# A change to a kernel

A Trainium2 kernel in raw Bass. Each change is traced through the code before it is run; then its result is given, and at the end why.

## The inputs

From the reference program:

~~~python
D_MODEL = 1024
BATCH = 1
SEQ = 256
DEPTH = 2
HEAD_DIM = 64
N_DIFF_HEADS = 4
DIFF_V_DIM = 2 * HEAD_DIM
DIFF_QK = N_DIFF_HEADS * 2 * HEAD_DIM
DIFF_WIDTH = N_DIFF_HEADS * DIFF_V_DIM
N_FOX_HEADS = 8
FOX_WIDTH = N_FOX_HEADS * HEAD_DIM
N_BUCKETS = 32
MAX_DISTANCE = 128
Q_BLOCK = 128
N_KEYS = 128
N_EXPERTS = N_KEYS * N_KEYS
PEER_HEADS = 8
PEER_TOPK = 16
PEER_QDIM = 256
PEER_HALF = PEER_QDIM // 2
TOKEN_BLOCK = 128
EPS = 1e-6
IN_SIZES = (DIFF_QK, DIFF_QK, DIFF_WIDTH, FOX_WIDTH, FOX_WIDTH, FOX_WIDTH, N_FOX_HEADS, D_MODEL, D_MODEL)
IN_WIDTH = sum(IN_SIZES)
CTX_LEN = 256
GRID_W = 64
N_MOD = 9
D_FF = 2816
FNET_GROUPS = 4
FNET_GROUP_DIM = 128
FNET_DIM = FNET_GROUPS * FNET_GROUP_DIM
NA_HEADS = 8
NA_HEAD_DIM = 64
NA_DIM = NA_HEADS * NA_HEAD_DIM
NA_KH = 8
NA_KW = 16
AB_IN_DIM = FNET_DIM + 3 * NA_DIM
AB_OUT_DIM = FNET_DIM + NA_DIM
MLA_HEADS = 8
MLA_NOPE = 128
MLA_ROPE = 64
MLA_V = 128
MLA_Q_RANK = 384
MLA_KV_RANK = 128
ROPE_BASE = 10000.0
def setup_inputs(seed=0):
    out = dict(first_inputs(seed))
    for name, value in second_inputs(seed + 1).items():
        if name != "x":
            out[name + "_2"] = value
    return out
def setup_inputs(seed=0):
    import zlib
    import numpy as np
    out = dict(_drawn_inputs(seed))
    spreads = {}
    factors = {'b_forget': 2.676,
     'diff_subln_g': 4.432,
     'norm2_g': 6.366,
     'final_norm_g': 2.815,
     'norm_g_2': 8.0,
     'ab_rpb_2': 8.0,
     'mla_g_q_2': 8.0,
     'mla_g_kv_2': 26.296,
     'final_g_2': 7.883}
    for name, (base, spread) in spreads.items():
        noise = np.random.default_rng([zlib.crc32(name.encode()), seed]).standard_normal(out[name].shape)
        drawn = base * np.exp(spread * noise) if base else spread * noise
        out[name] = __import__('jax').numpy.asarray(drawn.astype(out[name].dtype))
    for name, factor in factors.items():
        out[name] = (out[name] * factor).astype(out[name].dtype)
    return out
~~~

## The kernel

This version passes the check below. Parts that the changes do not touch are left out, as marked.

~~~python
import math
from contextlib import ExitStack
import numpy as np
import concourse.bass as bass
from concourse import mybir
F32 = mybir.dt.float32
F32R = mybir.dt.float32r
U32 = mybir.dt.uint32
ALU = mybir.AluOpType
ACT = mybir.ActivationFunctionType
AX = mybir.AxisListType.X
P = 128
D = 1024
KD = D // P
S = 256
NB = S // P
DEPTH = 2
EPS = 1e-6
HD = 64
NH = 8
ND = 4
NKEYS = 128
TOPK = 16
PH = 8
SLOTS = PH * TOPK
DFF = 2816
KF = DFF // P
NMOD = 9
NEG = -1e30
RING = 8
UW = 1024
# ... lines 32 to 38 stand in the diff
    ENGINES = ("pe", "act", "dve", "pool", "sp")
    def __init__(self, sem):
        self.sem = {e: sem(f"{e}_done") for e in self.ENGINES}
        self.count = {e: 0 for e in self.ENGINES}
        self.work = {e: [] for e in self.ENGINES}
        self.seen = {e: {} for e in self.ENGINES}
    def wait(self, e, eng, tokens):
        for s, v in tokens:
            if self.seen[e].get(id(s), 0) < v:
                eng.wait_ge(s, v)
                self.seen[e][id(s)] = v
    def op(self, e, tokens, emit):
        self.count[e] += 1
        def run(eng):
            self.wait(e, eng, tokens)
            emit(eng).then_inc(self.sem[e], 1)
        self.work[e].append(run)
        return (self.sem[e], self.count[e])
    def many(self, e, tokens, emits):
        self.count[e] += 1
        def run(eng):
            self.wait(e, eng, tokens)
            for emit in emits:
                last = emit(eng)
            last.then_inc(self.sem[e], 1)
        self.work[e].append(run)
        return (self.sem[e], self.count[e])
    def part(self, e, tokens, run_part):
        def run(eng):
            self.wait(e, eng, tokens)
            run_part(eng)
        self.work[e].append(run)
# ... lines 71 to 78 left out
def turns(eng, n, body, head=0, tail=0, width=RING):
    for st in range(head):
        body(0, st)
    k = (n - head - tail) // width
    at = head
    if k >= 2:
        with eng.Fori(0, k) as i:
            for j in range(width):
                body(i, head + j)
        at = head + k * width
    for st in range(at, n):
        body(0, st)
class Steps:
    def __init__(self, steps):
        self.steps, self.live, self.result = steps, True, None
    def step(self):
        try:
            next(self.steps)
        except StopIteration as end:
            self.live, self.result = False, end.value
    def finish(self):
        while self.live:
            self.step()
        return self.result
def drain(steps):
    return Steps(steps).finish()
def program(nc, io, places):
    with ExitStack() as ctx:
        sem = lambda name: ctx.enter_context(nc.semaphore(name))
        q = Queues(sem)
        pe = lambda t, f: q.op("pe", t, f)
        act = lambda t, f: q.op("act", t, f)
        dve = lambda t, f: q.op("dve", t, f)
        pool = lambda t, f: q.op("pool", t, f)
        bank = [ctx.enter_context(nc.psum_tensor(f"bank{i}", [P, 512], F32)) for i in range(8)]
        def sb(stack, name, shape, dt=F32):
            return stack.enter_context(nc.sbuf_tensor(name, shape, dt))
        ring = sb(ctx, "ring", [P, RING, UW])
        slot_full = [sem(f"slot_full{i}") for i in range(RING)]
        unit_done = sem("unit_done")
        evac = sem("evac")
# ... lines 120 to 127 stand in the diff
        small = {}
        def load(name, stack=ctx):
            a = io[name]
            small[name] = sb(stack, name + "_sb", list(a.shape))
            return q.dma("act", [], small[name][:], a, loads)
        load("ident")
        load("half")
        for name in ("cond", "ada_b", "norm_g", "ones", "cdft", "tdft"):
            load(name)
        stat = sb(ctx, "stat", [P, 2, 16])
        attn_p = sb(ctx, "attn_p", [P, 2, 512])
        attn_pt = sb(ctx, "attn_pt", [P, 2, 512])
        bufs = dict(p=[attn_p[:, i, :] for i in range(2)], pt=[attn_pt[:, i, :] for i in range(2)], stat=stat)
        hT = sb(ctx, "hT", [P, KD, S])
        xc = sb(ctx, "xc", [P, KD, S])
        ctxK = sb(ctx, "ctxK", [P, 4, S])
        ctxV = sb(ctx, "ctxV", [P, NB, 512])
        gs = sb(ctx, "gs", [P, 2, 512])
        rs = sb(ctx, "rs", [P, 2, 512])
# ... lines 147 to 152 stand in the diff
        loaded = q.dma("act", [], x[:], io["x"], loads)
        for name in ("causal", "norm1_g", "norm2_g", "final_norm_g", "subln_g", "lam", "b_forget",
                     "tri", "pick", "relb", "w_ff", "keysT", "iota16"):
            loaded = load(name, block1)
        ident = small["ident"]
        def stream(sp):
            u0 = 0
            for start, n in segments:
                def step(i, st, start=start, u0=u0):
                    u = u0 + st
                    if u >= RING:
                        sp.wait_ge(unit_done, i * RING + (u - RING + 1))
                    sp.dma_start(ring[:, u % RING, :], io["stream"][i * RING + start + st]
                                 ).then_inc(slot_full[u % RING], 16)
                turns(sp, n, step, head=0 if u0 else RING)
                u0 += n
        q.part("sp", [], stream)
        def unit_wait(eng, u0, i, st):
            u = u0 + st
            eng.wait_ge(slot_full[u % RING], (i + (u // RING + 1)) * 16)
            return ring[:, u % RING, :]
        def project(after, n, mms, evacs, dve_evac=False):
# ... lines 175 to 177 left out
            def pe_part(eng):
                def step(i, st):
                    w = unit_wait(eng, u0, i, st)
                    eng.wait_ge(evac, i * RING + max(0, e0 + st - 3))
                    out = bank[st % 4]
                    for cols, terms in mms(w, st):
                        for t, (lhsT, rhs) in enumerate(terms):
                            last = eng.matmul(out[:, cols], lhsT, rhs, start=(t == 0), stop=(t == len(terms) - 1))
                    last.then_inc(unit_done, 1)
                turns(eng, n, step, head=4 if n >= 4 else 0)
            q.part("pe", after, pe_part)
            def out_part(eng):
                def step(i, st):
                    eng.wait_ge(unit_done, i * RING + (u0 + st + 1))
                    evacs(eng, bank[st % 4], i * RING + st).then_inc(evac, 1)
# ... lines 193 to 195 left out
        def two_heads(e, bk, dst, t, first, T):
            for m in range(2):
                last = e.activation(dst[:, first + 2 * t + m, 0:T], bk[:, 0:T], ACT.Copy, scale=small["half"][:, m:m + 1])
            return last
        def feature_major(w, actT, cols, kt=KD, first=0):
            return [(slice(0, cols.stop - cols.start),
                     [(w[:, (first + k) * P:(first + k + 1) * P], actT[:, k, cols]) for k in range(kt)])]
        def token_major(after, n, act_of, width, kpu, blocks):
            u0 = state["unit"]
            state["unit"] += n
            def pe_part(eng):
                for st in range(n):
                    w = unit_wait(eng, u0, 0, st)
                    for kk in range(kpu):
                        k = st * kpu + kk
                        for b in range(blocks):
                            for c in range(width // 512):
                                last = eng.matmul(bank[b * (width // 512) + c][:, :], act_of(k, b),
                                                  w[:, kk * width + c * 512:kk * width + (c + 1) * 512],
                                                  start=(k == 0), stop=(k == n * kpu - 1))
                    last.then_inc(unit_done, 1)
            q.part("pe", after, pe_part)
            return [(unit_done, u0 + n)]
        def unit_mm(tokens, mms):
            u0 = state["unit"]
            state["unit"] += 1
            def part(eng):
                w = unit_wait(eng, u0, 0, 0)
                for o, a, b, first, last_ in mms(w):
                    last = eng.matmul(o, a, b, start=first, stop=last_)
                last.then_inc(unit_done, 1)
            q.part("pe", tokens, part)
            return (unit_done, u0 + 1)
# ... lines 229 to 275 left out
        def finish(hist, n):
            h = hist[n]
            old = hist[n - 2] if n >= 2 else None
            job, pr, pt, tb, ob, nt = h["job"], h["pr"], h["pt"], h["tb"], h["ob"], h["nt"]
            h["tr"] = q.many("pe", h["wt"] + ([old["copy"]] if old else []), [
                (lambda e, c=c: e.transpose(tb[:, c * P:(c + 1) * P], pr[:, c * P:(c + 1) * P], ident[:]))
                for c in range(nt)])
            h["copy"] = act([h["tr"]] + ([old["pv"]] if old else []),
                            lambda e: e.activation(pt[:, 0:nt * P], tb[:, 0:nt * P], ACT.Copy))
            mm = []
            for orow, terms in job["values"](pt):
                for t, (lhsT, rhs) in enumerate(terms):
                    mm.append(lambda e, o=ob[orow, 0:P], a=lhsT, b=rhs, s=(t == 0), z=(t == len(terms) - 1):
                              e.matmul(o, a, b, start=s, stop=z))
            h["pv"] = q.many("pe", [h["copy"]] + ([old["out"]] if old else []), mm)
            h["out"] = job["out"]([h["pv"]], ob)
# ... lines 292 to 298 left out
        qkT = sb(block1, "qkT", [P, 24, S])
# ... lines 300 to 305 left out
        cand = sb(block1, "cand", [P, 2, TOPK * TOPK])
        scores = [qkT[:, 16:24, :].rearrange("p a (b n) -> p (a b) n", n=NKEYS),
# ... lines 308 to 314 left out
        topv = sb(block1, "topv", [P, 2 * PH, TOPK])
        topi = sb(block1, "topi", [P, 2 * PH, TOPK], U32)
        topf = sb(block1, "topf", [P, 2 * PH, TOPK])
        bestv = sb(block1, "bestv", [P, PH, TOPK])
        besti = sb(block1, "besti", [P, PH, TOPK], U32)
# ... lines 320 to 328 left out
        def norm_tokens(after, g, out_tok=None, outT=hT, cols=0):
# ... lines 330 to 334 left out
            ends = []
# ... lines 336 to 356 left out
        def layer_one(layer, after):
            L = layer
# ... lines 359 to 370 left out
            allT = slice(0, S)
            qd = project(h, 8, lambda w, t: feature_major(w, hT, allT),
# ... lines 373 to 437 left out
            at = drain(attention(ready, jobs, bufs))
# ... lines 439 to 457 left out
            def merge_pe(eng):
                for st in range(KD):
                    w = unit_wait(eng, u0, 0, st)
                    eng.wait_ge(evac, e0 + st - 3)
                    for j, src in enumerate((dT, fT1)):
                        for k in range(ND):
                            last = eng.matmul(bank[st % 4][:, j * S:(j + 1) * S], w[:, (j * ND + k) * P:(j * ND + k + 1) * P],
                                              src[:, k, :], start=(k == 0), stop=(k == ND - 1))
                    last.then_inc(unit_done, 1)
            q.part("pe", dd + at, merge_pe)
            tok = dd + at
            for st in range(KD):
                bk = bank[st % 4]
                m1 = dve(tok + [(unit_done, u0 + st + 1)], lambda e, st=st, bk=bk: e.tensor_tensor(
                    mergedT[:, st, :], bk[:, 0:S], gateT[:, st, :], ALU.mult))
                m2 = dve([], lambda e, st=st, bk=bk: e.tensor_tensor(
                    sq[:, 0, (st % 2) * S:(st % 2 + 1) * S], bk[:, S:2 * S], gateT[:, KD + st, :], ALU.mult))
                q.part("dve", [m1, m2], lambda e, st=st: e.tensor_tensor(
                    mergedT[:, st, :], mergedT[:, st, :], sq[:, 0, (st % 2) * S:(st % 2 + 1) * S], ALU.add).then_inc(evac, 1))
            od = token_major([(evac, e0 + KD)], KD, lambda k, b: mergedT[:, k, b * P:(b + 1) * P], D, 1, NB)
            xe = []
            for b in range(NB):
                for c in range(2):
# ... lines 481 to 506 stand in the diff
            down = up.down()
            gather(L, 1, d1 + first, 0, up.groups, beside=up)
            last = gather(L, 1, [], up.groups, SLOTS // GROUP - up.groups)
            ctx_done = residuals(down, 0, 2 * L, [CTX])
            return last + [ctx_done]
        def chain(a, b, pause):
            a, b, n = Steps(a), Steps(b), 0
            while a.live or b.live:
                if a.live:
                    a.step()
                if b.live and n >= pause:
                    b.step()
                n += 1
                yield
            return a.result, b.result
        def top16(src, vals, ids, after):
            a = dve(after, lambda e: e.max(out=vals[:, 0:8], in_=src))
            i = dve([a], lambda e: e.max_index(out=ids[:, 0:8], in_max=vals[:, 0:8], in_values=src))
# ... lines 525 to 546 stand in the diff
            oh = scores[b].rearrange("p a n -> p (a n)").rearrange("p (h s j) -> p h s j", h=PH, s=TOPK)
            t3 = topf[:, :, :].rearrange("p (h two) j -> p h two j", two=2)
            for half in range(2):
                sel = bf2[:, half].unsqueeze(3).to_broadcast([P, PH, TOPK, TOPK])
                io4 = small["iota16"][:, :].unsqueeze(1).unsqueeze(1).to_broadcast([P, PH, TOPK, TOPK])
                src = t3[:, :, half, :].unsqueeze(2).to_broadcast([P, PH, TOPK, TOPK])
                c = dve([a, f], lambda e, sel=sel, io4=io4: e.tensor_tensor(oh, sel, io4, ALU.is_equal))
                c = dve([c], lambda e, src=src: e.tensor_tensor(oh, oh, src, ALU.mult))
                a = dve([c], lambda e, half=half: e.tensor_reduce(bf2[:, half], oh, AX, ALU.add))
            ex = expf[:, b, :].rearrange("p (h s) -> p h s", h=PH)
            a = dve([a], lambda e: e.scalar_tensor_tensor(out=ex, in0=bf2[:, 0], scalar=float(NKEYS), in1=bf2[:, 1],
                                                          op0=ALU.mult, op1=ALU.add))
            gt = gates[:, b, :].rearrange("p (h s) -> p h s", h=PH)
            c = dve([g], lambda e: e.tensor_tensor(gt, bestv[:], bestv[:, :, 0:1].to_broadcast([P, PH, TOPK]), ALU.subtract))
            c = act([c], lambda e: e.activation(gates[:, b, :], gates[:, b, :], ACT.Exp))
            c = dve([c], lambda e: e.tensor_reduce(gsum[:], gt, AX, ALU.add))
            c = dve([c], lambda e: e.reciprocal(gsum[:], gsum[:]))
            c = dve([c], lambda e: e.tensor_tensor(gt, gt, gsum[:].unsqueeze(2).to_broadcast([P, PH, TOPK]), ALU.mult))
            return [a, c]
        row_full = [sem(f"row_full{i}") for i in range(GROUP)]
        rows_used, g_idx, g_gel, g_wts, g_iss = (sem(n) for n in (
# ... lines 568 to 570 left out
        def gather(L, b, after, first, n, beside=None, side=None):
# ... lines 572 to 577 left out
            def pool_part(eng):
                def step(i, g):
                    eng.wait_ge(g_idx, i * 2 + (g0 + g + 1))
                    for t, tab in enumerate((io[f"expert_u{L}"], io[f"expert_v{L}"])):
                        for s in range(GROUP):
                            used(eng, i, g, (t - 1) * GROUP + s + 1)
                            eng.sem_inc(g_iss, 1)
                            eng.indirect_dma_start(
                                out=gring[:, s, :], out_offset=None, in_=tab,
                                in_offset=bass.IndirectOffsetOnAxis(ap=idx[:, (first + g) % 2, s:s + 1], axis=0)
                            ).then_inc(row_full[s], 16)
                turns(eng, n, step, head=1 if n % 2 else 2, width=2)
            q.part("pool", after, pool_part)
            def take(eng, i, g):
                used(eng, i, g - 1, 0)
                eng.activation(idx[:, (first + g) % 2, :], expf[:, b, bass.ds(i * (2 * GROUP) + (first + g) * GROUP, GROUP)],
                               ACT.Copy).then_inc(g_idx, 1)
# ... lines 595 to 603 left out
            def dve_step(eng, i, g):
# ... lines 605 to 616 left out
                for s in range(GROUP):
                    eng.wait_ge(row_full[s], i * 64 + (2 * (g0 + g) + 2) * 16)
                    used(eng, i, g, GROUP + s)
                    eng.scalar_tensor_tensor(out=x[:, b, :], in0=gring[:, s, :], scalar=wts[:, s:s + 1],
                                             in1=x[:, b, :], op0=ALU.mult, op1=ALU.add).then_inc(rows_used, 1)
# ... lines 622 to 634 left out
        LAT, CTX = 0, 1
# ... lines 636 to 647 left out
        def mod_norm(after, L, j, streams, out):
            ends, low = [], []
# ... lines 650 to 675 left out
        class FfnUp:
            def __init__(self, after, h, f):
                self.h, self.f = h, f
                self.u0, self.e0, self.h0 = state["unit"], state["evac"], state["half"]
                state["unit"] += 3 * KF
                state["evac"] += KF
                state["half"] += KF
                self.groups = KF // 2
                q.part("pe", after, self.pe)
            def place(self, st):
                return bank[(st // 2) % 4][:, (st % 2) * S:(st % 2 + 1) * S]
            def pe(self, eng):
                def step(i, st):
                    w = unit_wait(eng, self.u0, i, st)
                    if st % 2 == 0:
                        eng.wait_ge(evac, i * (RING // 2) + (self.e0 + max(0, st // 2 - 3)))
                    for k in range(KD):
                        last = eng.matmul(self.place(st), w[:, k * P:(k + 1) * P], self.h[:, k, :],
                                          start=(k == 0), stop=(k == KD - 1))
                    last.then_inc(unit_done, 1)
                turns(eng, 2 * KF, step, head=4)
            def act(self, eng, i, g):
                for m in (2 * g, 2 * g + 1):
                    eng.wait_ge(unit_done, i * RING + (self.u0 + 2 * m + 2))
                    eng.wait_ge(evac, i * (RING // 2) + (self.e0 + max(0, m - 1)))
                    eng.activation(gs[:, m % 2, 0:S], self.place(2 * m), ACT.Silu).then_inc(half_done, 1)
            def dve(self, eng, i, g):
                for m in (2 * g, 2 * g + 1):
                    eng.wait_ge(half_done, i * (RING // 2) + (self.h0 + m + 1))
                    eng.tensor_tensor(self.f[:, i * (RING // 2) + m, :], gs[:, m % 2, 0:S], self.place(2 * m + 1),
                                      ALU.mult).then_inc(evac, 1)
            def down(self):
                d0 = self.u0 + 2 * KF
                def part(eng):
                    def step(i, st):
                        w = unit_wait(eng, d0, i, st)
                        for m in range(KD):
                            last = eng.matmul(bank[m][:, 0:S], w[:, m * P:(m + 1) * P], self.f[:, i * RING + st, :],
                                              start=(st == 0), stop=(isinstance(i, int) and st == KF - 1))
                        last.then_inc(unit_done, 1)
                    turns(eng, KF, step, head=3, tail=3)
                q.part("pe", [(evac, self.e0 + KF), (half_done, self.h0 + KF)], part)
                return [(unit_done, d0 + KF)]
        def split_high(eng, u0, s0, i, st):
            w = unit_wait(eng, u0, i, st)
            eng.wait_ge(unit_done, i * RING + (u0 + st - SPLIT + 1))
            eng.activation(wr[:, (s0 + st) % SPLIT, :], w, ACT.Copy).then_inc(w_high, 1)
        def split_low(eng, u0, s0, i, st):
            eng.wait_ge(w_high, i * RING + (s0 + st + 1))
# ... lines 725 to 730 left out
        def ffn(after, L, j, streams):
            T = S * len(streams)
# ... lines 733 to 744 left out
            def pe_up(eng):
                def step(i, st):
                    eng.wait_ge(w_low, i * RING + (s0 + st + 1))
                    if st % 2 == 0:
                        eng.wait_ge(evac, i * (RING // 2) + (e0 + max(0, st // 2 - deep + 1)))
                    sl = (s0 + st) % SPLIT
                    for k in range(KD):
                        ks = slice(k * P, (k + 1) * P)
                        last = three(eng, place(st), wr[:, sl, ks], wl[:, sl, ks], hr[:, k, 0:T], hl[:, k, 0:T],
                                     k == 0, k == KD - 1)
                    last.then_inc(unit_done, 1)
                turns(eng, 2 * KF, step, head=4)
            def act_up(eng):
                split_high(eng, u0, s0, 0, 0)
                split_high(eng, u0, s0, 0, 1)
                def step(i, m):
                    if m < KF - 1:
                        split_high(eng, u0, s0, i, 2 * m + 2)
                        split_high(eng, u0, s0, i, 2 * m + 3)
                    eng.wait_ge(unit_done, i * RING + (u0 + 2 * m + (2 if T == S else 1)))
                    eng.wait_ge(evac, i * (RING // 2) + (e0 + max(0, m - 1)))
                    eng.activation(gs[:, m % 2, 0:T], place(2 * m), ACT.Silu).then_inc(half_done, 1)
                turns(eng, KF, step, head=2, tail=1, width=RING // 2)
            def dve_up(eng):
                split_low(eng, u0, s0, 0, 0)
                split_low(eng, u0, s0, 0, 1)
                def step(i, m):
                    if m < KF - 1:
                        split_low(eng, u0, s0, i, 2 * m + 2)
                        split_low(eng, u0, s0, i, 2 * m + 3)
                    eng.wait_ge(unit_done, i * RING + (u0 + 2 * m + 2))
                    eng.wait_ge(half_done, i * (RING // 2) + (h0 + m + 1))
                    eng.tensor_tensor(fT[:, i * (RING // 2) + m, 0:T], gs[:, m % 2, 0:T], place(2 * m + 1),
                                      ALU.mult).then_inc(evac, 1)
# ... lines 779 to 783 left out
            def act_down(eng):
                def step(i, st):
                    split_high(eng, d0, t0, i, st)
                    if st == 0:
                        eng.wait_ge(evac, e0 + KF)
                    eng.wait_ge(unit_done, i * RING + (d0 + st - 1))
                    eng.activation(fr[:, st % 2, 0:T], fT[:, i * RING + st, 0:T], ACT.Copy).then_inc(f_high, 1)
                turns(eng, KF, step)
            def dve_down(eng):
                def step(i, st):
                    split_low(eng, d0, t0, i, st)
                    eng.wait_ge(f_high, i * RING + (f0 + st + 1))
                    eng.tensor_tensor(fl_[:, st % 2, 0:T], fT[:, i * RING + st, 0:T], fr[:, st % 2, 0:T],
                                      ALU.subtract).then_inc(f_low, 1)
                turns(eng, KF, step)
            def pe_down(eng):
                def step(i, st):
                    eng.wait_ge(w_low, i * RING + (t0 + st + 1))
                    eng.wait_ge(f_low, i * RING + (f0 + st + 1))
                    sl = (t0 + st) % SPLIT
                    for m in range(KD):
                        ms = slice(m * P, (m + 1) * P)
                        last = three(eng, bank[m][:, 0:T], wr[:, sl, ms], wl[:, sl, ms], fr[:, st % 2, 0:T],
                                     fl_[:, st % 2, 0:T], st == 0, isinstance(i, int) and st == KF - 1)
                    last.then_inc(unit_done, 1)
                turns(eng, KF, step, head=3, tail=3)
            q.part("act", [], act_down)
            q.part("dve", [(evac, e0 + KF)], dve_down)
# ... lines 812 to 852 stand in the diff
            for st in range(KD):
                t = unit_mm(after, lambda w, st=st: [(bank[st][:, 0:T], w[:, k * P:(k + 1) * P], src(k), k == 0, k == KD - 1)
                                                     for k in range(KD)])
                r = residual(after + [t], L, 1, streams, st, bank[st])
                yield
            return [r]
        def mixer_ab(after, s, h, f, y, bias_ready=[]):
            n = mod_norm(after, 0, 1, [s], h)
            kt = ctxK if s == CTX else f[:, 12:16, :]
            vt = ctxV if s == CTX else f[:, 16:20, :].rearrange("p (b c) t -> p b (c t)", b=NB)
            yield
            ev, tiles = [], []
            for t in range(12):
                m = unit_mm(n + ev[t - 4:t - 3] if t >= 4 else n, lambda w, t=t: [
                    (bank[t % 4][:, 0:S], w[:, k * P:(k + 1) * P], h[:, k, 0:S], k == 0, k == KD - 1) for k in range(KD)])
                bk = bank[t % 4][:, 0:S]
                if t < 4:
                    ev.append(act([m], lambda e, t=t, bk=bk: e.activation(f[:, t, :], bk, ACT.Copy)))
                elif t < 8:
                    for head in range(2):
                        e_ = act([m], lambda e, t=t, bk=bk, head=head: e.activation(
# ... lines 874 to 888 left out
            for g in range(4):
                bk, bo, buf = bank[g % 2], bank[2 + g % 2], attn_p[:, g % 2, :]
# ... lines 891 to 927 left out
        def mixer_mla(after):
# ... lines 929 to 952 left out
            def kpart(eng):
                w = unit_wait(eng, u0, 0, 0)
                for hh in range(KD):
                    last = eng.matmul(bank[hh][:, :], w[:, hh * P:(hh + 1) * P], ckv, start=True, stop=True)
                last.then_inc(unit_done, 1)
# ... lines 958 to 961 left out
            def vpart(eng):
                w = unit_wait(eng, u0, 0, 1)
                for b in range(4):
                    for c in range(2):
                        last = eng.matmul(bank[2 * b + c][:, :], ckv[:, b * P:(b + 1) * P], w[:, c * 512:(c + 1) * 512],
                                          start=True, stop=True)
                last.then_inc(unit_done, 1)
# ... lines 969 to 974 left out
            ends = []
# ... lines 976 to 994 left out
            at = drain(attention(ends + ve + ke, jobs, bufs))
            return drain(back(at, 1, [LAT], lambda k: attn_o[:, k, :]))
        done = [loaded]
        for layer in range(DEPTH):
            done = layer_one(layer, done)
# ... lines 1000 to 1003 left out
        loads2 = [sem("loads2"), 0]
# ... lines 1005 to 1021 left out
        done = ffn(h, 0, 0, [LAT])
        bias_load = q.dma("act", done + [l2], small["na_bias"][:], io["na_bias"], [sem("bias_load"), 0])
        done = drain(mixer_ab(done, LAT, hT_one, mT_one, hT_one, [bias_load]))
        done = ffn(done, 0, 2, [LAT])
        done = ffn(done, 1, 0, [LAT, CTX])
        done = mixer_mla(done)
        done = ffn(done, 1, 2, [LAT])
# ... lines 1029 to 1032 left out
        stored = [sem("stored"), 0]
# ... lines 1034 to 1037 left out
        for name, deco in (("sp", block.sync), ("pe", block.tensor), ("act", block.scalar),
                           ("dve", block.vector), ("pool", block.gpsimd)):
            @deco
            def _(eng, name=name):
                for run in q.work[name]:
                    run(eng)
def _tiles(w):
    K, M = w.shape
    return w.reshape(K // P, P, M // P, P).transpose(2, 1, 0, 3).reshape(M // P, P, K)
def _rows(w, kpu=1):
    K, N = w.shape
    return w.reshape(K // P // kpu, kpu, P, N).transpose(0, 2, 1, 3).reshape(-1, P, kpu * N)
# ... lines 1050 to 1053 left out
def _bucket(dist):
    n = np.maximum(dist, 0)
    nf = np.maximum(n, 1).astype(np.float32)
    large = 16 + (np.log(nf / np.float32(16)) / np.float32(math.log(8)) * np.float32(16)).astype(np.int32)
    return np.where(n < 16, n, np.minimum(large, 31))
def _layout(v):
    f = np.float32
    runs = {}
    for L in range(DEPTH):
        w = v["w_in"][L]
        dq, dk, dv, fq, fk, fv = (w[:, i * 512:(i + 1) * 512] for i in range(6))
        g = w[:, 3080:]
        runs[f"one{L}"] = [_tiles(dq), _tiles(fq), _tiles(dk), _tiles(fk), _tiles(g),
# ... lines 1067 to 1073 stand in the diff
    ab = v["ab_w_in_2"][0]
    runs["ab"] = [_tiles(ab[:, 0:1536]), _rows(ab[:, 1536:], 2), _tiles(v["ab_w_out_2"][0])]
    wi = v["mla_w_in_2"][0]
    uq = v["mla_w_uq_2"][0].reshape(384, 8, 192)
    wr = np.concatenate([uq[:, :, 128:], np.zeros((384, 8, HD), f)], 2)
    uq = np.concatenate([uq[:, :, :128].reshape(384, 1024), wr.reshape(384, 1024)], 1)
    uq = _tiles(uq).reshape(8, 2, P, 384).transpose(0, 2, 1, 3).reshape(8, P, 768)
    uq = np.concatenate([uq, np.zeros((8, P, UW - 768), f)], 2)
    runs["mla"] = [_tiles(np.concatenate([wi, wi[:, 512:]], 1)), uq,
                   v["mla_w_uk_2"][0][None], v["mla_w_uv_2"][0][None], _tiles(v["mla_w_o_2"][0])]
    places, at = {}, 0
    for name, parts in runs.items():
# ... lines 1086 to 1088 left out
    io = {"stream": np.concatenate([a for parts in runs.values() for a in parts], 0)}
    io["x"] = v["x"][0].reshape(NB, P, D).transpose(1, 0, 2)
    io["half"] = np.kron(np.eye(2), np.full((HD, 1), HD ** -0.5)).astype(f)
    io["ident"] = np.eye(P, dtype=f)
# ... lines 1093 to 1109 left out
    for L in range(DEPTH):
# ... lines 1111 to 1147 left out
def kernel(**inputs):
# ... lines 1149 to 1152 left out
    io = {n: nc.dram_tensor("in_" + n, a.shape, F32, kind="ExternalInput").ap() for n, a in arrays.items()}
    io["out"] = nc.dram_tensor("out_0", (P, KD, S), F32, kind="ExternalOutput").ap()
# ... lines 1155 to 1158 left out
~~~

## The check

Each version is built for the chip and then run in the instruction-level simulator with its race detector on. The run must end, and the outputs must be finite and agree with the reference within bounds. A version can fail by a data race, a semaphore race, a deadlock, NaN or inf, wrong values, a read of memory that it has not written, or a refusal by the build. The simulator fills memory that was never written with NaN and refuses most reads of bytes that still belong to an earlier tile.

## Change 1, to the kernel above

~~~diff
--- before.py
+++ after.py
@@ -32,7 +32,7 @@
 SPLIT = 4
 GROUP = 8
 GBUF = 4
-ORDER = ("one0", "ada0", "ada1", "ffn00", "one1", "ab", "ffn01", "ffn00", "ab", "ffn01", "ffn10", "mla", "ffn11")
+ORDER = ("one0", "ada0", "ffn00", "one1", "ada1", "ab", "ffn01", "ffn00", "ab", "ffn01", "ffn10", "mla", "ffn11")
 def lam_init(layer):
     return 0.8 - 0.6 * math.exp(-0.3 * layer)
 class Queues:
@@ -120,8 +120,10 @@
         w_high = sem("w_high")
         w_low = sem("w_low")
         f_high, f_low = sem("f_high"), sem("f_low")
+        mod_taken = sem("mod_taken")
+        mod_turned = sem("mod_turned")
         half_done = sem("half_done")
-        state = dict(unit=0, evac=0, half=0, split=0, fsplit=0)
+        state = dict(mod=0, unit=0, evac=0, half=0, split=0, fsplit=0)
         segments = [places[name] for name in ORDER]
         n_units = sum(n for _, n in segments)
         loads = [sem("loads"), 0]
@@ -147,6 +149,7 @@
         mods = sb(ctx, "mods", [P, DEPTH, NMOD * KD, 2])
         gA = sb(ctx, "gA", [P, DEPTH, 3, KD, 2])
         cond = sb(ctx, "cond_s", [P, KD, 2])
+        mod_row = sb(ctx, "mod_row", [2, D])
         q.dma("act", [], xc[:], io["ctxT"], loads)
         block1 = ExitStack()
         x = sb(block1, "x", [P, NB, D])
@@ -481,26 +484,31 @@
                     xs = x[:, b, c * 512:(c + 1) * 512]
                     xe.append(dve(od, lambda e, xs=xs, b=b, c=c: e.tensor_tensor(xs, bank[2 * b + c][:], xs, ALU.add)))
             h = norm_tokens(xe, small["norm2_g"][:, L], out_tok=t_tok)
-            qd = project(h, 16, lambda w, t: feature_major(w, hT, allT),
-                         lambda e, b, t: e.activation(qkT[:, t, :], b[:, 0:S], ACT.Copy))
-            last_block = qd + h
-            sc_all = []
-            for b in range(NB):
-                for j in range(4):
-                    m = q.many("pe", last_block, [
-                        (lambda e, c=c, j=j, b=b: e.matmul(bank[4 * b + j][:, c * P:(c + 1) * P],
-                                                           qkT[:, 4 * j + c, b * P:(b + 1) * P],
-                                                           small["keysT"][:, L, (4 * j + c) % 2, :], start=True, stop=True))
-                        for c in range(4)])
-                    sc_all.append(act([m], lambda e, b=b, j=j: e.activation(
-                        scores[b][:, 4 * j:4 * j + 4, :], bank[4 * b + j][:, :].rearrange("p (c n) -> p c n", c=4),
-                        ACT.Copy)))
-            done = drain(route(0, sc_all))
-            if L == 0:
-                ada = modulation_mm([loaded, cs] + sc_all)
-                side = Steps(chain(route(1, []), context_before_first_ffn(ada), pause=12))
-            else:
-                side = Steps(chain(route(1, []), mixer_ctx(), pause=0))
+            ev, sc0, tops = [], [], []
+            def scores_of(b, h, bk, after):
+                m = q.many("pe", after, [
+                    (lambda e, c=c: e.matmul(bk[:, c * P:(c + 1) * P], qkT[:, 2 * h + c, b * P:(b + 1) * P],
+                                             small["keysT"][:, L, c, :], start=True, stop=True)) for c in range(2)])
+                return act([m], lambda e: e.activation(
+                    scores[b][:, 2 * h:2 * h + 2, :], bk[:, 0:S].rearrange("p (c n) -> p c n", c=2), ACT.Copy))
+            for hh in range(PH + 1):
+                if hh < PH:
+                    for t in (2 * hh, 2 * hh + 1):
+                        bk = bank[t % 4][:, 0:S]
+                        m = unit_mm(h + ev[t - 4:t - 3] if t >= 4 else h, lambda w, bk=bk: [
+                            (bk, w[:, k * P:(k + 1) * P], hT[:, k, :], k == 0, k == KD - 1) for k in range(KD)])
+                        ev.append(act([m], lambda e, t=t, bk=bk: e.activation(qkT[:, t, :], bk, ACT.Copy)))
+                if hh:
+                    sc0.append(scores_of(0, hh - 1, bank[4 + hh % 2], ev[2 * hh - 1:2 * hh] + sc0[-2:-1]))
+                    tops.append(route_head(0, hh - 1, [sc0[-1]]))
+            sc1 = [scores_of(1, hh, bank[6 + hh % 2], h + ev[-1:]) if hh < 2 else None for hh in range(2)]
+            for hh in range(2, PH):
+                sc1.append(scores_of(1, hh, bank[6 + hh % 2], [sc1[hh - 2]]))
+            ada = Modulation(L, [loaded, cs] + sc1)
+            for j in range(4):
+                ada.take(j)
+            done = route_end(0, tops[-1])
+            side = Steps(chain(route(1, [sc1[-1]], ada), context_before_ffn(ada) if L == 0 else mixer_ctx(ada), pause=10 * (L == 0)))
             first = gather(L, 0, done, 0, SLOTS // GROUP, side=side)
             d1, ctx_ready = side.finish()
             up = FfnUp(ctx_ready, hT, qkT)
@@ -525,22 +533,23 @@
             m = dve([i], lambda e: e.match_replace(out=src, in_to_replace=vals[:, 0:8], in_values=src, imm_value=-3e38))
             a = dve([m], lambda e: e.max(out=vals[:, 8:16], in_=src))
             return dve([a], lambda e: e.max_index(out=ids[:, 8:16], in_max=vals[:, 8:16], in_values=src))
-        def route(b, after):
-            ends = []
-            for hp in range(2 * PH):
-                ends = [top16(scores[b][:, hp, :], topv[:, hp, :], topi[:, hp, :], after)]
-                after = []
-                if hp % 2:
-                    yield
-            f = dve(ends, lambda e: e.tensor_copy(topf[:], topi[:]))
+        def route_head(b, h, after):
+            for hp in (2 * h, 2 * h + 1):
+                e = top16(scores[b][:, hp, :], topv[:, hp, :], topi[:, hp, :], after)
+            c3 = cand[:, h % 2, :].rearrange("p (i j) -> p i j", i=TOPK)
+            v1 = topv[:, 2 * h, :].unsqueeze(2).to_broadcast([P, TOPK, TOPK])
+            v2 = topv[:, 2 * h + 1, :].unsqueeze(1).to_broadcast([P, TOPK, TOPK])
+            c = dve([e], lambda e: e.tensor_tensor(c3, v1, v2, ALU.add))
+            return top16(cand[:, h % 2, :], bestv[:, h, :], besti[:, h, :], [c])
+        def route(b, after, ada):
             for h in range(PH):
-                c3 = cand[:, h % 2, :].rearrange("p (i j) -> p i j", i=TOPK)
-                v1 = topv[:, 2 * h, :].unsqueeze(2).to_broadcast([P, TOPK, TOPK])
-                v2 = topv[:, 2 * h + 1, :].unsqueeze(1).to_broadcast([P, TOPK, TOPK])
-                c = dve(ends, lambda e, c3=c3, v1=v1, v2=v2: e.tensor_tensor(c3, v1, v2, ALU.add))
-                g = top16(cand[:, h % 2, :], bestv[:, h, :], besti[:, h, :], [c])
-                if h % 2:
-                    yield
+                g = route_head(b, h, after)
+                if h < 5:
+                    ada.take(4 + h)
+                yield
+            return route_end(b, g)
+        def route_end(b, g):
+            f = dve([g], lambda e: e.tensor_copy(topf[:], topi[:]))
             a = dve([g], lambda e: e.tensor_scalar(bi2[:, 0], besti[:], 4, None, ALU.logical_shift_right))
             c = dve([g], lambda e: e.tensor_scalar(bi2[:, 1], besti[:], 15, None, ALU.bitwise_and))
             a = dve([a, c], lambda e: e.tensor_copy(bf2[:], bi2[:]))
@@ -812,41 +821,61 @@
             q.part("pe", [(evac, e0 + KF), (half_done, h0 + KF)], pe_down)
             return [residuals([(unit_done, d0 + KF)] + hh, L, j, streams)]
         cs = act([loaded], lambda e: e.activation(cond[:], small["cond"][:], ACT.Silu))
-        def modulation_mm(after):
-            n = DEPTH * NMOD * KD
-            u0 = state["unit"]
-            state["unit"] += n
-            def part(eng):
-                def step(i, st):
-                    w = unit_wait(eng, u0, i, st)
-                    for k in range(KD):
-                        last = eng.matmul(bank[0][:, bass.ds(i * (2 * RING) + 2 * st, 2)], w[:, k * P:(k + 1) * P],
-                                          cond[:, k, :], start=(k == 0), stop=(k == KD - 1))
-                    last.then_inc(unit_done, 1)
-                turns(eng, n, step)
-            q.part("pe", after, part)
-            return [(unit_done, u0 + n)]
-        def modulation(after):
-            n = NMOD * KD
-            for L in range(DEPTH):
-                a = dve(after, lambda e, L=L: e.tensor_tensor(
-                    mods[:, L], bank[0][:, 2 * n * L:2 * n * (L + 1)].rearrange("p (n s) -> p n s", s=2),
+        class Modulation:
+            def __init__(self, L, after):
+                self.L, self.u0, self.r0 = L, state["unit"], state["mod"]
+                state["unit"] += NMOD * KD
+                state["mod"] += NMOD
+                def part(eng):
+                    def vector(i, j):
+                        eng.wait_ge(mod_taken, i + (self.r0 + j))
+                        for k in range(KD):
+                            w = unit_wait(eng, self.u0, i, j * KD + k)
+                            for c in range(2):
+                                last = eng.matmul(bank[c][0:2, :], cond[:, k, :], w[:, c * 512:(c + 1) * 512],
+                                                  start=(k == 0), stop=(k == KD - 1))
+                            last.then_inc(unit_done, 1)
+                        eng.wait_ge(mod_taken, i + (self.r0 + j + 1))
+                        for k in range(KD):
+                            last = eng.matmul(bank[3][:, bass.ds(i * (2 * KD) + (2 * KD) * j + 2 * k, 2)],
+                                              mod_row[:, k * P:(k + 1) * P], ident[0:2, 0:2], start=True, stop=True)
+                        last.then_inc(mod_turned, 1)
+                    vector(0, 0)
+                    with eng.Fori(0, NMOD - 1) as i:
+                        vector(i, 1)
+                q.part("pe", after, part)
+            def take(self, j):
+                def part(eng):
+                    eng.wait_ge(unit_done, self.u0 + (j + 1) * KD)
+                    if self.r0 + j:
+                        eng.wait_ge(mod_turned, self.r0 + j)
+                    eng.activation(mod_row[:, 0:512], bank[0][0:2, :], ACT.Copy)
+                    eng.activation(mod_row[:, 512:1024], bank[1][0:2, :], ACT.Copy).then_inc(mod_taken, 1)
+                q.part("act", [], part)
+            def finish(self):
+                L, n = self.L, NMOD * KD
+                a = dve([(mod_turned, self.r0 + NMOD)], lambda e: e.tensor_tensor(
+                    mods[:, L], bank[3][:, 0:2 * n].rearrange("p (n s) -> p n s", s=2),
                     small["ada_b"][:, L, :].unsqueeze(2).to_broadcast([P, n, 2]), ALU.add))
                 for j in range(3):
-                    b = dve([a], lambda e, j=j, L=L: e.tensor_scalar(gA[:, L, j], mods[:, L, (3 * j + 1) * KD:(3 * j + 2) * KD, :],
-                                                                    1.0, None, ALU.add))
-                    r = dve([b], lambda e, j=j, L=L: e.tensor_tensor(
+                    b = dve([a], lambda e, j=j: e.tensor_scalar(gA[:, L, j], mods[:, L, (3 * j + 1) * KD:(3 * j + 2) * KD, :],
+                                                                1.0, None, ALU.add))
+                    r = dve([b], lambda e, j=j: e.tensor_tensor(
                         gA[:, L, j], gA[:, L, j], small["norm_g"][:, L, j, :].unsqueeze(2).to_broadcast([P, KD, 2]), ALU.mult))
                     if j != 1:
                         gate = mods[:, L, (3 * j + 2) * KD:(3 * j + 3) * KD, :]
                         r = dve([a], lambda e, gate=gate: e.tensor_scalar(gate, gate, 0.5, None, ALU.mult))
-            return [r]
-        def context_before_first_ffn(ada):
-            m = modulation(ada)
+                return [r]
+        def context_before_ffn(ada):
+            m = ada.finish()
             yield
             return mod_norm(m, 0, 0, [CTX], hT)
-        def mixer_ctx():
-            r = yield from mixer_ab([], CTX, hT, qkT, hT)
+        def mixer_ctx(ada):
+            for _ in range(5):
+                yield
+            m = ada.finish()
+            yield
+            r = yield from mixer_ab(m, CTX, hT, qkT, hT)
             return mod_norm(r, 0, 2, [CTX], hT)
         def back(after, L, streams, src):
             T = S * len(streams)
@@ -1067,7 +1096,7 @@
                            _rows(np.concatenate([dv, fv], 1)),
                            np.concatenate([_tiles(v["w_diff_o"][L]), _tiles(v["w_fox_o"][L])], 2),
                            _rows(v["w_out"][L]), _tiles(v["w_query"][L])]
-        runs[f"ada{L}"] = [_tiles(v["ada_w_2"][L])]
+        runs[f"ada{L}"] = [_rows(v["ada_w_2"][L][:, j * D:(j + 1) * D]) for j in range(NMOD)]
         for j in range(2):
             gu = np.stack([_tiles(v["ffn_w_gate_2"][L, j]), _tiles(v["ffn_w_up_2"][L, j])], 1)
             runs[f"ffn{L}{j}"] = [gu.reshape(2 * KF, P, UW), _rows(v["ffn_w_down_2"][L, j])]
~~~

### Trace

1. The diff by hunk.
   - ORDER: `ada1` moves to sit between `one1` and `ab`.
   - Two semaphores, `mod_taken` and `mod_turned`, and a counter `state["mod"]`.
   - `mod_row` [2, 1024] fp32 in SBUF.
   - `layer_one`: the query projection becomes 16 `unit_mm` on banks 0-3. Block-0 scores go per head through banks 4/5, and block-1 scores through 6/7. `Modulation(L, ...)` runs once per layer, with `take(0..3)` before `route_end(0)`.
   - `route` splits into `route_head`, `route` and `route_end`.
   - `modulation_mm`/`modulation` become class `Modulation` (banks 0, 1, 3), and the context generators change.
   - `_layout`: ada units become row blocks, nine vectors of eight units.

2. Does the stream order match PE consumption? For L=0, trace order allocates the one0 units (the last 16 are the queries, t = 0..15), then 72 for `Modulation`, then 66 for `FfnUp`. ORDER has one0, ada0, ffn00. For L=1 it is one1, 72, then the ab units (`mixer_ab` is entered only after `ada.finish()`), then ffn01. ORDER has one1, ada1, ab, ffn01. `_rows` of a 1024x1024 slice gives 8 units and nine slices give 72, the same number as before. The orders agree.

3. Query loop, bank reuse. Trips t=0..3 wait on `h`. At t=4 the wait is `ev[0:1]`, the evacuation of bank 0, and t=15 waits ev[11], which evacuated bank 3. `evac` is no longer advanced by these tiles, and `project`'s bookkeeping goes with it, so `FfnUp.e0 = state["evac"]` stays equal to the real count. `unit_mm` still increments `unit_done` once per unit.

4. Scores of block 0. At hh=1, head 0 reads qkT tiles 0,1 after `ev[1:2]`, into bank 5. At hh=2, `sc0[-2:-1]` of a one-item list is empty, and bank 4 is fresh. At hh=3 it yields sc0[0], the reader of bank 5. At hh=8, head 7 waits ev[15] and sc0[5] (hh=6, bank 4). `keysT[:, L, c]` equals the old `(4*j+c) % 2` because tile 2h+c has parity c. scores[0] is qkT[:,16:24], disjoint from tiles 0..15, so early score writes cannot overwrite queries.

5. Scores of block 1. Heads 0 and 1 wait on `h + ev[-1:]`, and head 2 on sc1[0], the reader of bank 6. Could `route_end(0)` now overwrite something that these PE reads still need, since it waits for head 7 of block 0 only? It writes topf, bi2, bf2, scores[0], expf, gates and gsum. Some of those allocations are in lines left out. However, route(1) uses the same scratch beside `mixer_ab`, which writes qkT tiles through f, so sharing with those tiles is not indicated by the printed lines. scores[0] itself is tiles 16..23, outside the query tiles.

6. `route_head`. Both top16 calls write topv/topi, and the add waits on the second call's last DVE token. DVE's count is cumulative and the first call's operations have lower counts, with their chained waits, so v1 is complete. `cand[:, h % 2]` alternates. route(1) begins writing topv/bestv only after route_end(0) stands ahead of it on DVE; its waits put the copy from topi and the read of bestv behind it. `route_end` keeps the rest of the body, which holds no yield in the printed lines, and returns [a, c].

7. `Modulation` values. `cond[:, k, :]` is [128,2] and `w[:, c*512:...]` is [128,512], so the output is [2,512] fp32, one full bank on two partitions. Row unit k holds weight rows k*128+p, so eight accumulations give feature n of vector j. Each of the two groups has its own bank, so no start flag clears the other's bits. Then lhsT `mod_row[:, kP:(k+1)P]` [2,128] with the 2x2 identity gives [128,2] at column 16j+2k. With i=0..7 and j=1 the column is 16(i+1)+2k, ending at 142..143. `finish` reads columns 0..143 as [72,2], the old layout of mods. Repeated starts in bank 3 clear bits and not data, as the Trainium skill's PSUM page states, and nothing accumulates across those groups.

8. `Modulation` handshake, L=0 (r0=0). Vector 0 waits mod_taken>=0, does 16 matmuls and makes 8 increments of unit_done. take(0) waits unit_done>=u0+8, copies both banks and increments mod_taken to 1. PE waits 1, turns, and mod_turned becomes 1. Loop i=0: mod_taken>=1 passes, matmuls refill banks 0/1, and PE waits for 2. take(1) waits u0+16 and mod_turned>=1 before rewriting mod_row. The last trip, i=7, waits 8 and then 9, and mod_turned becomes 9.
   For L=1, r0=9: vector 0 waits 9, take(0) waits mod_turned>=9, and it ends at 18. In the loop unit_wait has st=8+k with i adding one ring turn; slots stay fixed because KD = RING = 8.
   Does the one increment cover both ACT copies? ScalarE's queue is strict FIFO, says the skill, and the increment is on the second copy. The two copies write disjoint halves.

9. Could the queues lock? PE stands in `Modulation` until take(8). ACT order: sc1 copies, takes 0..3, the Exp of route_end(0), then gather work interleaved with takes 4..8. That Exp waits on DVE, which waits on scores that are ahead of Modulation on PE. The gather needs Pool, ACT and DVE in its printed parts, not PE.
   `finish` on DVE for L=0 comes at n=10, after takes 4..8 at n=0..4. For L=1, pause=0: mixer_ctx yields at n=0..4, and finish comes at n=5, where `a.step()` already ran h=5, so take(8) of n=4 is queued. The gather's exact interleaving is in lines left out; each side step follows previously emitted work.

10. Other users of banks 0, 1 and 3. `Modulation` waits on sc1, whose ACT tokens come later than every ev, so the query banks are read out. Later PSUM users (mod_norm, mixer_ab, FfnUp) follow the token from `finish`, behind mod_turned and hence all takes. FfnUp waits on ctx_ready, derived from it. hT is rewritten by mod_norm after that token too, when the PE query reads are long complete.

11. First reads and operands. `cond` is written by `cs`, and ident and ada_b are covered by `loaded`, both in `Modulation`'s wait list. DVE inherits them through mod_turned. mods[:,1] and gA[:,1] are now produced at L=1; the context work in that layer uses index 0 only, and index 1 is first needed by `ffn(done, 1, ...)` afterwards. mod_row is fully written by each take. It costs 4 KiB per partition, a small growth, and the total cannot be formed from the printed lines. PE reads SBUF, and ACT reads PSUM and writes SBUF in fp32, all legal.

12. Weighing. No fault was met. The riskiest new access is ACT rewriting `mod_row`, and PE refilling banks 0/1, on each trip of the dynamic loop. `eng.wait_ge(mod_turned, self.r0 + j)` and `eng.wait_ge(mod_taken, i + (self.r0 + j))` close these. What remains open is space and the hidden gather interleaving. The forecast is a pass.

Verdict before the run: it passes the check (chance of passing: 80 in 100).

### Result

The version passed the check.

## Why change 1 passed

A near version failed with a data race:

~~~text
PsumBankConflict: PSUM bank conflict (core 0): PE WRITE(bank3) and the earlier DVE READ(bank3) both use PSUM bank 3, partitions 0-31, and nothing orders them: the earlier instruction is DVE instruction #2232 and engine PE is only synchronized with DVE instructions through #2231.
Prior Instruction I-15557 : DVE TensorTensor wait:S[mod_turned]>=18 out=[dt.float32@mods_set+144:[[288, 128], [1, 144]]] in=[dt.float32@bank3_set:[[512, 128], [1, 144]], dt.float32@ada_b_sb_set+72:[[144, 128], [1, 72], [0, 2]]] op=AluOpType.add  update:S[dve_done]++1
[cut]
~~~

From that version to this one:

~~~diff
--- before.py
+++ after.py
@@ -509,9 +509,7 @@
                 ada.take(j)
             done = route_end(0, tops[-1])
-            side = Steps(chain(route(1, [sc1[-1]], ada), context_before_ffn(ada) if L == 0 else mixer_ctx(), pause=10 * (L == 0)))
+            side = Steps(chain(route(1, [sc1[-1]], ada), context_before_ffn(ada) if L == 0 else mixer_ctx(ada), pause=10 * (L == 0)))
             first = gather(L, 0, done, 0, SLOTS // GROUP, side=side)
             d1, ctx_ready = side.finish()
-            if L:
-                ada.finish()
             up = FfnUp(ctx_ready, hT, qkT)
             down = up.down()
@@ -873,8 +871,10 @@
             yield
             return mod_norm(m, 0, 0, [CTX], hT)
-        def mixer_ctx():
+        def mixer_ctx(ada):
             for _ in range(5):
                 yield
-            r = yield from mixer_ab([], CTX, hT, qkT, hT)
+            m = ada.finish()
+            yield
+            r = yield from mixer_ab(m, CTX, hT, qkT, hT)
             return mod_norm(r, 0, 2, [CTX], hT)
         def back(after, L, streams, src):
~~~

The place where the near version broke was PSUM bank 3 in layer 1. `Modulation` turns its rows into `bank[3][:, ...]`, and `finish` has DVE read columns 0 to 143 of that bank into `mods[:, L]`. `mixer_ab` then makes PE write `bank[t % 4]`, which includes bank 3.

In this version `mixer_ctx` runs `m = ada.finish()` and passes `m` as `after` to `mixer_ab(m, CTX, hT, qkT, hT)`. There `n = mod_norm(after, ...)`, and each of the first four `unit_mm` calls takes `n`. The token `m` is a later DVE count than the bank 3 read, so a PE wait that descends from it covers that read. The body of `mod_norm` is left out; the pass agrees with its carrying `after` onward.

The near version called `mixer_ctx()`, gave `mixer_ab` an empty list, and ran `ada.finish()` only after `side.finish()`, under `if L:`. Nothing PE waited on then included that read. The message names it: DVE TensorTensor waiting `mod_turned` >= 18, reading bank 3 and `ada_b`, at #2232, while PE was synchronized only through #2231. Which PE instruction wrote is cut off; the next user is likely `FfnUp`, whose `place` reaches bank 3 and which waits on `ctx_ready`.

The deciding rule is the message's, and the skill's PSUM page agrees: two engines on one bank and quadrant need an order.

On a chip. No chip run of this version is shown, and a pass in the simulator leaves that open.

The trace in hindsight. The forecast was right. Step 10 decided it: later PSUM users follow the token from `finish`, which is the exact edge the near version lacked. It spoke of `mod_turned` and the takes, though the edge that matters is behind DVE's read of bank 3. Step 12 then named `mod_row` and the refill of banks 0 and 1 as riskiest, a different place from the one that failed nearby. Step 5 rested on left-out allocations, step 9 on the hidden gather interleaving, and step 10 on the unprinted body of `mod_norm`. The result settles, for the simulator, the open doubts about space and about the interleaving.

To carry over. When a result is gathered in a PSUM bank and another engine reads it out, check that the next writer of that bank waits on a token at or after that read, especially where the read-out call moves or its token is not passed on.
